# Prefetching the adaLN modulation weight units and the branch projection units one step ahead, with the modulation columns redistributed over the phases

A Trainium2 kernel in Tile, reviewed for correctness before it was run.

## The reference

~~~python
import jax, jax.numpy as jnp
from jax import lax
import numpy as np
D_MODEL = 1024
BATCH = 1
SEQ = 1024
DEPTH = 1
CHUNK = 128
GM_GROUPS = 8
GM_WIDTH = 512
GM_GROUP_DIM = GM_WIDTH // GM_GROUPS
N_HEADS = 8
N_KV_HEADS = 2
HEAD_DIM = 64
Q_PER_KV = N_HEADS // N_KV_HEADS
Q_WIDTH = N_HEADS * HEAD_DIM
KV_WIDTH = N_KV_HEADS * HEAD_DIM
WINDOW = 128
BLOCK = 128
N_BRANCH = 2
D_FF = ((-(-8 * D_MODEL // 3) + 255) // 256) * 256
IN_WIDTH = 2 * GM_WIDTH + Q_WIDTH + 2 * KV_WIDTH + N_BRANCH * D_MODEL
N_MOD = 6
EPS = 1e-6
NEG_INF = -1e30
kernel_name = "hybrid_gmlp_swa_alibi_adaln_encoder"
def rmsnorm(x, gain):
    xf = x.astype(jnp.float32)
    y = xf * lax.rsqrt(jnp.mean(xf * xf, axis=-1, keepdims=True) + EPS)
    return (y * gain.astype(jnp.float32)).astype(x.dtype)
def alibi_slopes():
    h = jnp.arange(1, N_HEADS + 1, dtype=jnp.float32)
    return jnp.exp2(-8.0 * h / N_HEADS)
def gmlp_branch(u, v, v_gain, w_s, b_s):
    b, s, _ = u.shape
    u = jax.nn.gelu(u)
    v = rmsnorm(jax.nn.gelu(v), v_gain)
    v = v.reshape(b, s // CHUNK, CHUNK, GM_GROUPS, GM_GROUP_DIM)
    mixed = jnp.einsum('gts,bnsgc->bntgc', w_s, v) + b_s.T[None, None, :, :, None]
    return u * mixed.reshape(b, s, GM_WIDTH)
def window_attention_branch(q, k, v, q_gain, k_gain, sink):
    b, s, _ = q.shape
    nb = s // BLOCK
    q = rmsnorm(q.reshape(b, s, N_HEADS, HEAD_DIM), q_gain)
    k = rmsnorm(k.reshape(b, s, N_KV_HEADS, HEAD_DIM), k_gain)
    v = v.reshape(b, s, N_KV_HEADS, HEAD_DIM)
    qb = q.reshape(b, nb, BLOCK, N_KV_HEADS, Q_PER_KV, HEAD_DIM)
    def band(t):
        tp = jnp.pad(t, ((0, 0), (BLOCK, BLOCK), (0, 0), (0, 0)))
        tp = tp.reshape(b, nb + 2, BLOCK, N_KV_HEADS, HEAD_DIM)
        return jnp.concatenate([tp[:, :-2], tp[:, 1:-1], tp[:, 2:]], axis=2)
    kb, vb = band(k), band(v)
    logits = jnp.einsum('bnqkgd,bnskd->bnkgqs', qb, kb).astype(jnp.float32) * (HEAD_DIM ** -0.5)
    qi = jnp.arange(BLOCK)[:, None]
    kj = jnp.arange(3 * BLOCK)[None, :]
    dist = jnp.abs(kj - BLOCK - qi)
    kpos = jnp.arange(nb)[:, None] * BLOCK - BLOCK + jnp.arange(3 * BLOCK)[None, :]
    valid = (dist <= WINDOW)[None] & ((kpos >= 0) & (kpos < s))[:, None, :]
    slopes = alibi_slopes().reshape(N_KV_HEADS, Q_PER_KV)
    bias = -slopes[:, :, None, None] * dist.astype(jnp.float32)[None, None]
    logits = jnp.where(valid[None, :, None, None], logits + bias[None, None], NEG_INF)
    sink_logit = jnp.broadcast_to(
        sink.astype(jnp.float32).reshape(1, 1, N_KV_HEADS, Q_PER_KV, 1, 1),
        logits.shape[:-1] + (1,))
    probs = jax.nn.softmax(jnp.concatenate([logits, sink_logit], axis=-1), axis=-1)[..., :-1]
    out = jnp.einsum('bnkgqs,bnskd->bnqkgd', probs.astype(vb.dtype), vb)
    return out.reshape(b, s, Q_WIDTH)
def hybrid_layer(x, c, w_ada, b_ada, norm1_g, w_in, gm_v_g, gm_w_s, gm_b_s,
                 q_norm_g, k_norm_g, attn_sink, w_a, w_b, w_o, norm2_g,
                 w_ffn_in, w_ffn_out):
    mod = jax.nn.silu(c) @ w_ada + b_ada
    sh1, sc1, gt1, sh2, sc2, gt2 = jnp.split(mod[:, None, :], N_MOD, axis=-1)
    h = rmsnorm(x, norm1_g) * (1.0 + sc1) + sh1
    z = h @ w_in
    cuts = np.cumsum([GM_WIDTH, GM_WIDTH, Q_WIDTH, KV_WIDTH, KV_WIDTH, D_MODEL]).tolist()
    u, v, q, k, va, gate_a, gate_b = jnp.split(z, cuts, axis=-1)
    a_out = gmlp_branch(u, v, gm_v_g, gm_w_s, gm_b_s) @ w_a
    b_out = window_attention_branch(q, k, va, q_norm_g, k_norm_g, attn_sink) @ w_b
    merged = jax.nn.sigmoid(gate_a) * a_out + jax.nn.sigmoid(gate_b) * b_out
    x = x + gt1 * (merged @ w_o)
    h2 = rmsnorm(x, norm2_g) * (1.0 + sc2) + sh2
    f_gate, f_up = jnp.split(h2 @ w_ffn_in, 2, axis=-1)
    x = x + gt2 * ((jax.nn.silu(f_gate) * f_up) @ w_ffn_out)
    return x
def setup_inputs(seed: int = 0) -> dict:
    key = jax.random.key(seed)
    ks = jax.random.split(key, 20)
    f32 = jnp.float32
    def nrm(k, shape, scale):
        return jax.random.normal(k, shape, f32) * scale
    def gain(k, shape):
        return 1.0 + 0.02 * jax.random.normal(k, shape, f32)
    L, D = DEPTH, D_MODEL
    return {
        "x": nrm(ks[0], (BATCH, SEQ, D), 1.0),
        "c": nrm(ks[1], (BATCH, D), 1.0),
        "w_ada": nrm(ks[2], (L, D, N_MOD * D), 0.5 * D ** -0.5),
        "b_ada": nrm(ks[3], (L, N_MOD * D), 0.02),
        "norm1_g": gain(ks[4], (L, D)),
        "w_in": nrm(ks[5], (L, D, IN_WIDTH), D ** -0.5),
        "gm_v_g": gain(ks[6], (L, GM_WIDTH)),
        "gm_w_s": nrm(ks[7], (L, GM_GROUPS, CHUNK, CHUNK), CHUNK ** -0.5),
        "gm_b_s": gain(ks[8], (L, GM_GROUPS, CHUNK)),
        "q_norm_g": gain(ks[9], (L, HEAD_DIM)),
        "k_norm_g": gain(ks[10], (L, HEAD_DIM)),
        "attn_sink": nrm(ks[11], (L, N_HEADS), 0.5),
        "w_a": nrm(ks[12], (L, GM_WIDTH, D), GM_WIDTH ** -0.5),
        "w_b": nrm(ks[13], (L, Q_WIDTH, D), Q_WIDTH ** -0.5),
        "w_o": nrm(ks[14], (L, D, D), D ** -0.5),
        "norm2_g": gain(ks[15], (L, D)),
        "w_ffn_in": nrm(ks[16], (L, D, 2 * D_FF), D ** -0.5),
        "w_ffn_out": nrm(ks[17], (L, D_FF, D), D_FF ** -0.5),
    }
def reference(x, c, w_ada, b_ada, norm1_g, w_in, gm_v_g, gm_w_s, gm_b_s,
              q_norm_g, k_norm_g, attn_sink, w_a, w_b, w_o, norm2_g,
              w_ffn_in, w_ffn_out):
    for l in range(DEPTH):
        x = hybrid_layer(x, c, w_ada[l], b_ada[l], norm1_g[l], w_in[l], gm_v_g[l],
                         gm_w_s[l], gm_b_s[l], q_norm_g[l], k_norm_g[l], attn_sink[l],
                         w_a[l], w_b[l], w_o[l], norm2_g[l], w_ffn_in[l], w_ffn_out[l])
    return x
_drawn_inputs = setup_inputs
def setup_inputs(seed=0):
    import zlib
    import numpy as np
    out = dict(_drawn_inputs(seed))
    spreads = {}
    factors = {'b_ada': 2.792,
     'norm1_g': 8.0,
     'gm_v_g': 8.0,
     'gm_b_s': 8.0,
     'q_norm_g': 8.0,
     'k_norm_g': 8.0,
     'attn_sink': 8.0,
     'norm2_g': 8.0}
    for name, (base, spread) in spreads.items():
        noise = np.random.default_rng([zlib.crc32(name.encode()), seed]).standard_normal(out[name].shape)
        drawn = base * np.exp(spread * noise) if base else spread * noise
        out[name] = __import__('jax').numpy.asarray(drawn.astype(out[name].dtype))
    for name, factor in factors.items():
        out[name] = (out[name] * factor).astype(out[name].dtype)
    return out
~~~

## The kernel before

This version passed the check below.

Parts that the change does not touch are left out, as marked.

~~~python
from contextlib import ExitStack
import concourse.bass as bass
import concourse.tile as tile
from concourse import mybir
from concourse.masks import make_identity
from concourse._compat import with_exitstack
F32 = mybir.dt.float32
F32R = mybir.dt.float32r
BF16 = mybir.dt.bfloat16
AF = mybir.ActivationFunctionType
ALU = mybir.AluOpType
AX = mybir.AxisListType
PSUM = bass.MemoryType.PSUM
P = 128
D = 1024
S = 1024
KT = D // P
HALF = 512
NT = HALF // P
NB = S // P
GW = 512
GROUPS = 8
HD = 64
NH = 8
NKV = 2
QPK = NH // NKV
DFF = 2816
NF = DFF // P
EPS = 1e-6
NEG = -1e30
UNIT = 1024
FA, FB, FC = 2, 1, 4
@with_exitstack
def kernel_body(
# ... lines 35 to 49 left out
    w_s: bass.AP,
    w_ab: bass.AP,
    w_o: bass.AP,
    w_gate: bass.AP,
# ... lines 54 to 56 left out
):
# ... lines 58 to 70 left out
    V, A, G, T = (Engine(e) for e in (nc.vector, nc.scalar, nc.gpsimd, nc.tensor))
    pool = lambda name, bufs=1, **kw: tc.tile_pool(name=name, bufs=bufs, **kw)
# ... lines 73 to 78 left out
    dram = ctx.enter_context(tc.tile_pool(name="dram", bufs=1, space=bass.MemoryType.DRAM))
# ... lines 80 to 86 left out
    def mm_bank():
        return psum.tile([P, 512], F32, tag="mm", name=nm("mm"))
    def at_bank():
        return psum.tile([P, 512], F32, tag="at", name=nm("at"))
    def tmp(dt=F32):
        return t2.tile([P, 512], dt, tag="t2", name=nm("t2"))
    def stream(tag):
        return t2.tile([P, 512], F32, tag=tag, name=nm(tag), bufs=2)
    def midt(dt, shape):
        return mid.tile([P, 2048], dt, tag="mid", name=nm("mid")).rearrange(
            "p (a b) -> p a b", a=shape
        )
    def hid():
        return hpool.tile([P, 2048], F32R, tag="h", name=nm("h")).rearrange(
# ... lines 101 to 103 left out
    def jt(dt, shape):
        return jpools[0].tile([P, 2048], dt, tag="j", name=nm("j")).rearrange(
            "p (a b) -> p a b", a=shape
        )
    def sm(n, name):
        return small.tile([P, n], F32, tag=name, name=nm(name))
# ... lines 110 to 113 left out
    def after(ins, prev):
        if prev is not None:
            tc.add_manual_dep(
# ... lines 117 to 120 left out
    def raw_unit(src):
        r = wpool.tile([P, UNIT], F32, tag="raw", name=nm("raw"))
        load(r, src)
        return r
    def unit(src, eng=None, raw=None):
        r = raw if raw is not None else raw_unit(src)
        h = wpool.tile([P, UNIT], F32R, tag="wh", name=nm("wh"))
        l = wpool.tile([P, UNIT], F32R, tag="wl", name=nm("wl"))
        A.copy(h, r)
        (eng or V).tensor_tensor(l, r, h.bitcast(F32), op=ALU.subtract)
        return h, l
    def mm3(out, a, b, first, last):
        T.matmul(out, a[0], b[0], start=first, stop=False)
        T.matmul(out, a[0], b[1], start=False, stop=False)
        T.matmul(out, a[1], b[0], start=False, stop=last)
    ident = const.tile([P, P], F32, tag="ident", name="ident")
    make_identity(nc, ident)
    identr = const.tile([P, P], F32R, tag="identr", name="identr")
    V.tensor_copy(identr, ident)
    ones = const.tile([P, P], F32, tag="ones", name="ones")
    V.memset(ones, 1.0)
    zeros = const.tile([P, P], F32R, tag="zeros", name="zeros")
    V.tensor_scalar(zeros, ones, 0.0, None, op0=ALU.mult)
    nhalf = const.tile([P, 16], F32, tag="nhalf", name="nhalf")
    V.memset(nhalf, -0.5)
    epsc = const.tile([P, 1], F32, tag="epsc", name="epsc")
    V.memset(epsc, EPS)
    cc = const.tile([P, 72], F32, tag="cc", name="cc")
    bada, g1c, g2c, bsT = cc[:, :48], cc[:, 48:56], cc[:, 56:64], cc[:, 64:72]
    badap = const.tile([P, 48], F32, tag="badap", name="badap")
    def load_cond():
        crow = wpool.tile([P, UNIT], F32, tag="raw", name="crow")[0:1, :]
# ... lines 153 to 155 left out
    def silu_rows(crow):
        pcs = [at_bank() for _ in range(2)]
        for i, pc in enumerate(pcs):
            T.matmul(pc, ones[0:1, :], crow[:, i * 512 : (i + 1) * 512], start=True, stop=True)
        return pcs
    def silu_cond(pcs):
        for i, pc in enumerate(pcs):
            A.activation(silu_c[:, i * 512 : (i + 1) * 512], pc, AF.Silu)
    mod = const.tile([P, 48], F32, tag="mod", name="mod")
    acc_mod = const.tile([P, 48], F32, tag="acc_mod", name="acc_mod")
    SH1, SC1, GT1, SH2, SC2, GT2 = (8 * i for i in range(6))
    def ada_dot(r, col):
        V.scalar_tensor_tensor(
            out=r, in0=r, scalar=1.0, in1=silu_c, op0=ALU.mult, op1=ALU.mult,
            accum_out=acc_mod[:, col : col + 1],
        )
    def ada_end(col, gain=None):
        o = mod[:, col : col + 1]
        if gain is None:
            V.tensor_scalar(o, acc_mod[:, col : col + 1], bada[:, col : col + 1],
                            0.5 if GT1 <= col < SH2 else 1.0, op0=ALU.add, op1=ALU.mult)
        else:
            V.scalar_tensor_tensor(
                out=o, in0=acc_mod[:, col : col + 1], scalar=badap[:, col : col + 1],
                in1=gain, op0=ALU.add, op1=ALU.mult,
            )
    def ada_pair(k):
# ... lines 183 to 185 left out
    x1d = dram.tile([D, S], F32, tag="x1d", name="x1d")
    NP = NF // 2
    wS = dram.tile([NP, P, 4 * HALF], F32, tag="wS", name="wS")
    tA = dram.tile([NP, P, 4 * HALF], F32, tag="tA", name="tA")
    tB = dram.tile([NP, P, 4 * HALF], F32, tag="tB", name="tB")
    rows_d = lambda n, name, w=HALF: dram.tile([n, P, w], F32, tag=name, name=name)
# ... lines 192 to 196 left out
    silu_c = cpool.tile([P, D], F32, tag="c", name="silu_c")
    rows = apool.tile([P, GW + 2 * HD + NH], F32, tag="rows", name="rows")
    vgain, gq, gk = rows[:, :GW], rows[:, GW : GW + HD], rows[:, GW + HD : GW + 2 * HD]
    sinkb = rows[:, GW + 2 * HD :]
    gqk = apool.tile([P, HD], F32, tag="gqk", name="gqk")
    nsink = apool.tile([P, NH], F32, tag="nsink", name="nsink")
    bias = apool.tile([P, NH, 384], BF16, tag="bias", name="bias")
# ... lines 204 to 208 left out
    def bias_base():
        d0, d1 = tmp()[:, :384], tmp()[:, :384]
        G.iota(d0, pattern=[[1, 384]], base=-P, channel_multiplier=-1,
               allow_small_or_imprecise_dtypes=True)
        V.tensor_scalar(d1, d0, -1.0, None, op0=ALU.mult)
        V.tensor_tensor(d0, d0, d1, op=ALU.max)
# ... lines 215 to 222 left out
    kbuf = apool.tile([P, 2, NKV, 5 * P], F32R, tag="kbuf", name="kbuf")
    def open_bank(bank, one, zero):
        T.matmul(bank, zero, one.unsqueeze(1).to_broadcast([P, 4, P]), start=True, stop=False)
    def rstd(sums, n, r):
        ms = sm(5, "ms")
        V.tensor_scalar(ms[:, :n], sums, 1.0 / D, EPS, op0=ALU.mult, op1=ALU.add)
        G.tensor_tensor(r[:, :n], ms[:, :n], nhalf[:, :n], op=ALU.pow)
    def col_rstd(ss, n, r):
        pt = at_bank()
        for i in range(n):
            T.matmul(pt[:, i : i + 1], ss[:, i * P : (i + 1) * P], ones[:, 0:1], start=True, stop=True)
        rstd(pt[:, :n], n, r)
    def spread(r, n):
        bc = at_bank()
        for i in range(n):
            T.matmul(bc[:, i * P : (i + 1) * P], r[:, i : i + 1].to_broadcast([P, P]), ident,
                     start=True, stop=True)
        return bc[:, : n * P]
    def ss_tile():
        return small.tile([P, 640], F32, tag="ss", name=nm("ss"), bufs=1)
    rcol = [const.tile([P, 5], F32, tag=f"rcol{i}", name=f"rcol{i}") for i in range(4)]
# ... lines 244 to 257 left out
    def split(src, dh, dl, eng=None):
        A.copy(dh, src)
        (eng or V).tensor_tensor(dl, src, dh.bitcast(F32), op=ALU.subtract)
    def kv_norms(banks, n):
        ms = sm(10, "kms")
# ... lines 263 to 276 left out
    def v_tile(ps):
        vt = attp.tile([P, 2, P], F32R, tag="vt", name=nm("vt"), bufs=5)
# ... lines 279 to 312 left out
    def q_split(q):
        q3 = q.rearrange("p (h d) -> p h d", d=HD)
        out = []
        for g in range(2):
            qg = q3[:, g * 4 : g * 4 + 4, :]
            qhl = attp.tile([P, 512], F32R, tag="pt", name=nm("qhl"), bufs=6)
# ... lines 319 to 334 left out
    def scores(b, koff, kv, qs):
# ... lines 336 to 340 left out
        for j in range(QPK):
            h = kv * QPK + j
            ps = at_bank()
            T.matmul(ps[:, :n], qs[:, h, :], kbuf[:, 0, kv, kc], start=True, stop=False)
            T.matmul(ps[:, :n], qs[:, h, :], kbuf[:, 1, kv, kc], start=False, stop=True)
            lb = attp.tile([P, 384], F32, tag="lb", name=nm("lb"), bufs=8)[:, :n]
            V.tensor_tensor_reduce(
# ... lines 348 to 365 left out
    def transposed(lbs):
        pts = []
        for c in range(0, lbs[0].shape[-1], P):
# ... lines 369 to 371 left out
            pH = attp.tile([P, 512], F32R, tag="pt", name=nm("pH"), bufs=6)
            pL = attp.tile([P, 512], F32R, tag="pt", name=nm("pL"), bufs=6)
# ... lines 374 to 391 left out
    EARLY = 6
    Q = HALF
    firsts, raw2 = {}, []
    def first_unit(i):
        r = raw_unit(w_gate[EARLY - 2 + i])
        h, l = (firsts[p][:, i * UNIT : (i + 1) * UNIT] for p in range(2))
        A.copy(h, r)
        V.tensor_tensor(l, r, h.bitcast(F32), op=ALU.subtract)
        return h, l
    halo_v = {}
    x1B = []
    h2 = [None, None]
    h2m = []
    h_next = []
    early = []
    sums = []
    ada_queue = (
        [(GT1 + i, None) for i in range(8)]
        + [(SC2 + i, g2c[:, i : i + 1]) for i in range(8)]
        + [(SH2 + i, None) for i in range(8)]
        + [(GT2 + i, None) for i in range(8)]
    )
    def ada_next(n):
        for _ in range(n):
            if ada_queue:
                col, gain = ada_queue.pop(0)
                ada_dot(raw_unit(w_ada2[col - GT1]), col)
                ada_end(col, gain)
    def x_rows(hf, k):
        return xT[k * P : (k + 1) * P, hf * HALF : (hf + 1) * HALF]
    def flat(t):
        return t.rearrange("p a b -> p (a b)")
    def added(dst, src):
        V.tensor_tensor(dst, dst, src, op=ALU.add)
    next_x = {}
    def x_square(i):
        if i == 0:
            next_x["ms"] = sm(8, "xms")
        t, c = i // 2, i % 2
        xk = stream("hs")
        load(xk, xr[t * P : (t + 1) * P, c * 512 : (c + 1) * 512])
        A.activation(xk, xk, AF.Square, accum_out=next_x["ms"][:, i : i + 1])
    def x_rstd():
        m = next_x["ms"].rearrange("p (t c) -> p t c", c=2)
        s = sm(4, "xs4")
        V.tensor_tensor(s, m[:, :, 0], m[:, :, 1], op=ALU.add)
        rstd(s, NT, rcol[1])
    shd = const.tile([P, 8], F32, tag="shd", name="shd")
# ... lines 440 to 482 left out
    def gate_prep_a(d):
        raws[d] = raw_unit(w_ga[d]), raw_unit(w_gb[d])
        gunits[d] = [unit(None, V, raws[d][0])]
    def gate_prep_b(d):
# ... lines 487 to 492 left out
    def gate_prep_c(d):
        r, s1 = raws.pop(d)
        added(r[:, :Q], s1)
        added(r[:, Q:], r[:, :Q])
# ... lines 497 to 500 left out
    GSTEP = ((0, 0, "B11", 0), (1, 0, "T3", 1), (0, 1, "B21", 0), (2, 0, "N2", 2),
             (1, 1, "T4", 1), (3, 0, "T1", 2), (2, 1, "B22", 2))
    def gate_step(d, i):
# ... lines 504 to 508 left out
        for k in range(4):
            ks = slice(part * Q + k * P, part * Q + (k + 1) * P)
            for j, (p, q) in enumerate(((0, 0), (0, 1), (1, 0))):
                T.matmul(bank, w[p][:, ks], t[q][:, k, :], start=first and k + j == 0,
                         stop=k == 3 and j == 2, skip_group_check=True)
    gate_t, base_t, branch_t = {}, {}, {}
    def gate_evict(d, i):
        bank, g, c = acc[d, GSTEP[i][3]], gate_t.get(d), base_t.get(d)
        if i == 0:
            base_t[d] = stream("xs")
            A.copy(base_t[d], bank)
            gate_t[d] = midt(F32, 4)
        elif i == 2:
            A.activation(g[:, 0, :], bank, AF.Tanh, scale=0.5)
        else:
# ... lines 524 to 530 left out
    def gating(d, hf=None, out=None):
# ... lines 532 to 535 left out
        for h in range(2) if hf is None else (hf,):
            o = g[:, 2 * h, :] if out is None or h else out
            V.tensor_tensor(o, g[:, 2 * h, :], g[:, 2 * h + 1, :], op=ALU.add)
            if out is None or h:
                store(md[h][d], o)
    def half(hf):
        base = hf * NT
        koff = 0 if hf == 0 else NT - 1
        if hf == 0:
            in_order[0] = True
            xt = [midt(F32, 1) for _ in range(3)]
            xt = [xt[k // 3][:, 0, k % 3 * 640 : (k % 3 + 1) * 640] for k in range(KT)]
# ... lines 548 to 554 left out
            r = ada_pair(0)
            wq0, wk0 = raw_unit(w_q[0]), raw_unit(w_kv[0])
            cond = silu_rows(crow)
            ss = ss_tile()
# ... lines 559 to 570 left out
            for i in range(NT + 1):
                T.matmul(total[:, i : i + 1], ss[:, i * P : (i + 1) * P], ones[:, 0:1], start=True,
                         stop=True)
            root = sm(5, "ms")
            A.activation(root, total[:, : NT + 1], AF.Sqrt, scale=1.0 / D, bias=epsc)
            ada_dot(r[:, 0, :], SC1)
            ada_end(SC1, g1c[:, 0:1])
            ada_dot(r[:, 1, :], SH1)
            V.reciprocal(rcol[0], root)
            wq = unit(None, V, wq0)
            wk = [wpool.tile([P, UNIT], F32R, tag=x, name=nm(x)) for x in ("wh", "wl")]
            A.copy(wk[0], wk0)
            r = ada_pair(1)
            ada_dot(r[:, 0, :], SC1 + 1)
            rb = ss_tile()
            A.copy(rb[:, :HALF], spread(rcol[0], NT))
# ... lines 587 to 600 left out
        for k in range(KT):
            if hf == 0:
# ... lines 603 to 607 left out
                V.scalar_tensor_tensor(out=x, in0=x, scalar=mod[:, SC1 + k : SC1 + k + 1], in1=rb,
                                       op0=ALU.mult, op1=ALU.mult)
                ada_end(SH1 + k)
                A.activation(hH[k // 4][:, k % 4, :], x[:, :HALF], AF.Identity, bias=sh)
                if k == 0:
                    V.tensor_tensor(wk[1], wk0, wk[0].bitcast(F32), op=ALU.subtract)
                A.activation(h4, x[:, HALF:], AF.Identity, bias=sh)
                A.activation(x[:, HALF:], x[:, HALF:], AF.Identity, bias=sh)
                G.tensor_tensor(hl4[:, KT + k, :], x[:, HALF:], h4.bitcast(F32), op=ALU.subtract)
                if 0 < k < KT - 1:
                    ada_dot(r[:, 0, :], SC1 + k + 1)
                V.scalar_tensor_tensor(out=hL[k // 4][:, k % 4, :], in0=x[:, :HALF], scalar=sh,
                                       in1=hH[k // 4][:, k % 4, :].bitcast(F32),
                                       op0=ALU.add, op1=ALU.subtract)
                if k < KT - 1:
                    ada_end(SC1 + k + 1, g1c[:, k + 1 : k + 2])
                    ada_dot(r[:, 1, :], SH1 + k + 1)
                store(x0d[k], x[:, :HALF])
                if k == 7:
                    for i in range(2):
                        x_square(i)
            else:
                if k == 0:
                    wq, wk = early.pop(0), early.pop(0)
                if k in (2, 4, 6):
                    ada_next(1)
            if k == 4:
                wk = unit(w_kv[1], V)
            if k % 2 == 1 and k < KT - 1:
                wq_next = unit(w_q[(k + 1) // 2], V)
            sts = [(hH[k // 4][:, k % 4, t * P : (t + 1) * P], hL[k // 4][:, k % 4, t * P : (t + 1) * P])
                   for t in range(NT)]
            ksts = sts + [(hl4[:, k, :], hl4[:, KT + k, :])] if hf == 0 else sts[1:]
            oq, ok = (k % 2) * 512, (k % 4) * 256
            q_parts = [(qps[t], sts[t], wq, oq, 512, True, True) for t in range(NT)]
            k_parts = [(kps[t], ksts[t], wk, ok, 256, hf == 1 or t == 4, hf == 1 or t % 2 or t == 4)
                   for t in range(nkv)]
            for group in ((q_parts, k_parts) if k == 4 else (q_parts + k_parts,)):
                for e in range(2):
                    for ps, st, w, o, n, first, last in group:
                        if e == 0:
                            T.matmul(ps, st[0], w[0][:, o : o + n], start=k == 0 and first, stop=False)
                            T.matmul(ps, st[0], w[1][:, o : o + n], start=False, stop=False)
                        else:
                            T.matmul(ps, st[1], w[0][:, o : o + n], start=False,
                                     stop=bool(k == KT - 1 and last))
            if k % 2 == 1 and k < KT - 1:
                wq = wq_next
# ... lines 656 to 663 left out
        wvs = [unit(w_v[0], V)]
        in_order[0] = True
        qraw = midt(F32, 4)
        for t in range(NT):
            (V.tensor_copy if t % 2 else A.copy)(qraw[:, t, :], qps[t])
        kraw, banks = [], []
        for b in range(3):
            w = 512 if hf == 0 and b < 2 else 256
            r = attp.tile([P, 512], F32, tag="pt", name=nm("kraw"), bufs=6)
# ... lines 673 to 682 left out
        srcs = [w_u[k] for k in range(4)] + [w_gb[0], w_ga[0], w_gb[1], w_ga[1], w_s]
        srcs += [w_ab[0], w_ab[1]]
        units = []
        ups = []
        gates0 = []
        due = [0]
        def prepare(eng=G):
            if srcs:
                units.append(unit(srcs.pop(0), eng))
        def begin_unit():
            r = raw_unit(srcs.pop(0))
            h, l = (wpool.tile([P, UNIT], F32R, tag=x, name=nm(x)) for x in ("wh", "wl"))
            A.copy(h, r)
# ... lines 696 to 710 left out
        def u_filler(k, ts):
            wu = units[k // 2]
            if not ups:
                ups.extend(mm_bank() for _ in range(NT))
            o = (k % 2) * 512
# ... lines 716 to 732 left out
        def fill(n):
            for _ in range(n):
                if fillers:
                    f = fillers.pop(0)
                    f[0](*f[1:])
        if hf == 0:
# ... lines 739 to 761 left out
            def x_low(k):
                hi, lo = (t[k // 4][:, k % 4, :] for t in h_next)
                V.scalar_tensor_tensor(out=lo, in0=xks.pop(k),
                                       scalar=mod[:, SH1 + k : SH1 + k + 1],
                                       in1=hi.bitcast(F32), op0=ALU.add, op1=ALU.subtract)
# ... lines 767 to 778 left out
        kdt = mid.tile([P, 2048], F32, tag="mid", name=nm("kd")).rearrange(
# ... lines 780 to 879 left out
        for gp in range(GROUPS // 2):
            pg = at_bank()
            for e in range(2):
                g = 2 * gp + e
                wc = slice(g * P, (g + 1) * P)
                mm3(pg[:, e * 256 : (e + 1) * 256], (ws[0][:, wc], ws[1][:, wc]),
                    (vH[:, g, :], vL[:, g, :]), True, True)
            for e in range(2):
                g = 2 * gp + e
                uu = ut[:, :, g * HD : (g + 1) * HD]
                V.scalar_tensor_tensor(
                    out=uu, in0=pg[:, e * 256 : (e + 1) * 256].rearrange("p (n d) -> p n d", d=HD),
                    scalar=bsT[:, g : g + 1], in1=uu, op0=ALU.add, op1=ALU.mult,
                )
        def gate_act(pg):
            sg = tmp()
            A.activation(sg, pg, AF.Tanh, scale=0.5)
            return sg
        sgs = [gate_act(pg) for pg in gates0]
        prepare()
        for ct in range(4):
            pt = at_bank()
            for t in range(NT):
                T.transpose(pt[:, t * P : (t + 1) * P], ut[:, t, ct * P : (ct + 1) * P], ident)
            split(pt, gH[:, ct, :], gL[:, ct, :])
        gates = sgs
        wab = units[9:11]
        abr = []
        def x_low_unit(i):
            early.append(unit((w_q[0], w_kv[0])[i], V))
        jobs = []
        if hf == 0:
            x_spread()
            x_load(0)
            x_load(1)
            jobs.extend((k, lambda k=k: x_mod(k)) for k in range(KT))
            jobs.append((7, lambda: x_mod(KT)))
        else:
            apool_ctx.close()
            jpools.append(ffn_ctx.enter_context(pool("j", 6, reuse_waits="tile")))
            kinds = (lambda: midt(F32R, 4)), (lambda: jt(F32R, 4)), hid
            blk["B22"] = (hH[1], hL[1])
            chunk = [block_load(0)]
            def block_job(k, part):
                block_sums(k, part, chunk[0], kinds)
                if part and k < 3:
                    chunk[0] = block_load(k + 1)
            jobs.extend((2 * k + p, lambda k=k, p=p: block_job(k, p)) for k in range(4) for p in range(2))
        for d in range(KT):
            in_order[0] = d < 2
            if d == 0:
                abr.append(raw_unit(w_ab[2]))
            elif d + 1 < KT:
                wab.append(unit(None, V, abr.pop(0)))
                if d + 2 < KT:
                    abr.append(raw_unit(w_ab[d + 2]))
            else:
                if hf == 0:
                    x_low_unit(0)
                    x_low_unit(1)
                else:
                    gate_prep_a(2)
                    gate_prep_b(2)
            ms = []
            for br, t in ((1, (oH, oL)), (0, (gH, gL))):
                pb = mm_bank()
                for k in range(4):
                    kc = slice(br * Q + k * P, br * Q + (k + 1) * P)
                    mm3(pb, (wab[d][0][:, kc], wab[d][1][:, kc]), (t[0][:, k, :], t[1][:, k, :]),
                        k == 0, k == 3)
                if d < 2:
                    sg = gates.pop(0)
                    V.scalar_tensor_tensor(out=sg, in0=sg, scalar=1.0, in1=pb, op0=ALU.add,
                                           op1=ALU.mult)
                    ms.append(sg)
                else:
                    c = tmp()
                    A.copy(c, pb)
                    j = 2 * hf + br
                    store(pd[d][:, j * Q : (j + 1) * Q], c)
            if d < 2:
                V.tensor_tensor(ms[0], ms[0], ms[1], op=ALU.add)
                store(md[hf][d], ms[0])
            in_order[0] = False
            while jobs and jobs[0][0] <= d:
                jobs.pop(0)[1]()
            if hf == 0 or d in (1, 3, 5):
                ada_next(1 + (hf == 0 and d in (2, 5)))
    half(0)
    half(1)
    m0 = []
    def m_tiles(kind):
        return [(kind(F32R, 4), kind(F32R, 4)) for _ in range(2)]
    m_src = {}
    def m_load(m, hf, k, t=None):
        m_src[k] = t = stream("hs") if t is None else t
        load(t, md[hf][k])
    def m_split(m, k):
        h, l = (x[:, k % 4, :] for x in m[k // 4])
        split(m_src.pop(k), h, l)
    branch_load(2)
    for d in range(2, KT):
        last = d == KT - 1
        gate_step(d, 0)
        gate_evict(d, 0)
        if d > 2:
            gate_step(d - 1, 6)
        gate_prep_c(d)
        if d > 2:
            gate_evict(d - 1, 6)
        gate_step(d, 1)
        gate_evict(d, 1)
        gate_step(d, 2)
        gate_evict(d, 2)
        if d > 2:
            if last:
                m0.extend(m_tiles(midt))
                for k in range(2):
                    m_load(m0, 0, k)
                m_src[6] = tmp()
                gating(d - 1, None, m_src[6])
            else:
                gating(d - 1)
        if not last:
            branch_load(d + 1)
        gate_step(d, 3)
        gate_evict(d, 3)
        if not last:
            gate_prep_a(d + 1)
        else:
            wo_next = unit(w_o[0])
            for k in (0, 1):
                m_split(m0, k)
                m_load(m0, 0, k + 2)
        gate_step(d, 4)
        gate_evict(d, 4)
        if not last:
            gate_prep_b(d + 1)
        else:
            m_split(m0, 6)
            for k in (2, 3):
                m_split(m0, k)
                m_load(m0, 0, k + 2)
            m_src[7] = tmp()
            gating(d, 0, m_src[7])
        gate_step(d, 5)
        gate_evict(d, 5)
    for k in (4, 5, 7):
        m_split(m0, k)
    gate_step(KT - 1, 6)
    gate_evict(KT - 1, 6)
    gating(KT - 1, 1)
    m = m0
    for hf in range(2):
        if hf == 1:
            h2[0] = [[hid(), hid()], [hid(), hid()]]
            x1B.extend([midt(F32, 4), midt(F32, 4)])
            h2m.extend([midt(F32, 4), midt(F32, 4)])
            for part in range(2):
                firsts[part] = flat(jt(F32R, 4))
        ss = ss_tile()[:, :HALF]
        def mod2(d):
            xk = stream("hs")
            load(xk, x1d[d * P : (d + 1) * P, :HALF])
            hi, lo = (t[d // 4][:, d % 4, :] for t in h2[0])
            modulate(xk, rb, d, SC2, SH2, hi, lo, h2m[d // 4][:, d % 4, :])
        for d in range(KT):
            wo = wo_next
            if d < KT - 1:
                wo_next = unit(w_o[d + 1])
            elif hf == 0:
                wo_next = unit(w_o[0])
            else:
                raw1 = raw_unit(w_gate[1])
                raw2.append(raw_unit(w_gate[2]))
            if hf == 1 and d == 6:
                early.append(unit(w_gate[0], V))
# ... lines 1057 to 1066 left out
            if hf == 1:
                if d == 0:
                    col_rstd(sums[0], NT, rcol[2])
                elif d == 1:
                    rb = spread(rcol[2], NT)
                if d:
                    mod2(d - 1)
            x1 = tmp() if hf == 0 else x1B[d // 4][:, d % 4, :]
            V.scalar_tensor_tensor(out=x1, in0=pw, scalar=mod[:, GT1 + d : GT1 + d + 1], in1=xk,
                                   op0=ALU.mult, op1=ALU.add)
            sumsq(x1, d == 0, ss)
            store(x1d[d * P : (d + 1) * P, hf * HALF : (hf + 1) * HALF], x1)
            if hf == 0:
                if d == 0:
                    m1 = m_tiles(jt)
                else:
                    m_split(m1, d - 1)
                m_load(m1, 1, d)
                if d == KT - 1:
                    m_split(m1, d)
                ada_next(2)
            if hf == 1 and d == KT - 1:
                mod2(d)
                early.append(unit(None, V, raw1))
        in_order[0] = False
        sums.append(ss)
        if hf == 0:
            m = m1
    assert not ada_queue
    def fpt(name):
        return jt(F32R, 4)
    B11, B21 = ((h2[0][0][q], h2[0][1][q]) for q in range(2))
    T1, T2 = ((fpt(f"{n}h"), fpt(f"{n}l")) for n in ("tt1", "tt2"))
    def split_low(src, h, l):
        V.tensor_tensor(l, src, h.bitcast(F32), op=ALU.subtract)
    def split2(src, h, l):
        A.copy(h, src)
        split_low(src, h, l)
    def pool_dma(dst, src):
# ... lines 1106 to 1108 left out
    def wtiles(n=UNIT):
        h = wpool.tile([P, UNIT], F32R, tag="wh", name=nm("wh"))
        l = wpool.tile([P, UNIT], F32R, tag="wl", name=nm("wl"))
        return h[:, :n], l[:, :n]
    RG, RU, U = {}, {}, {}
    def gate_raw(f):
        r = wpool.tile([P, UNIT], F32, tag="raw", name=nm("raw"))
# ... lines 1116 to 1126 left out
    def prep(f, u, part):
        g, r = RG[f], RU.get(f)
        if part == 0:
            if u == 1:
                V.tensor_tensor(ws[:, Q:], r[:, :Q], r[:, Q:], op=ALU.add)
                V.scalar_tensor_tensor(out=ws[:, :Q], in0=ws[:, Q:], scalar=-1.0, in1=g[:, :Q],
                                       op0=ALU.mult, op1=ALU.subtract)
            elif u == 2:
                V.tensor_tensor(ws[:, Q:], g[:, :Q], r[:, :Q], op=ALU.add)
                V.tensor_tensor(ws[:, :Q], g[:, Q:], ws[:, :Q], op=ALU.subtract)
# ... lines 1137 to 1145 left out
    STEPS = ((0, 0, "B11", "a", True), (0, 1, "B21", "b", True), (1, 0, "T2", "a", False),
             (1, 1, "T1", "c", True), (2, 1, "T3", "a", False), (2, 0, "B22", "c", False),
             (3, 0, "T4", "a", False))
    BLK = {"B11": B11, "B21": B21, "T1": T1, "T2": T2}
    banks, keep, hidden = {}, {}, {}
    def product(f, i):
# ... lines 1152 to 1157 left out
        for k in range(4):
# ... lines 1159 to 1161 left out
            for j, (p, q) in enumerate(((h, x), (h, y), (l, x))):
                T.matmul(o, p, q, start=first and k + j == 0, stop=k == 3 and j == 2,
                         skip_group_check=True)
    def plain_row(f):
        o = banks[f, "x"] = at_bank()
# ... lines 1167 to 1173 left out
    def hidden_tiles(f):
        e, t = divmod(f, 2)
        if e not in hidden:
            hidden[e] = [mid.tile([P, 2048], F32, tag="mid", name=nm("hid"))]
# ... lines 1178 to 1181 left out
    def evict(f, i):
        a, b, c = (banks.get((f, x)) for x in "abc")
        e, t = divmod(f, 2)
        if i == 0:
            keep[f, "s"] = stream("hs") if f in (4, 5) else tmp()
            A.copy(keep[f, "s"], a)
        elif i == 1:
            s = keep[f, "s"]
            V.tensor_tensor(s, b, s, op=ALU.add)
            A.activation(s, s, AF.Silu)
        elif i == 2:
            keep[f, "v"] = tmp() if f == 1 else stream("xs")
            A.copy(keep[f, "v"], a)
        elif i == 3:
            keep[f, "c"] = stream("xs")
            A.copy(keep[f, "c"], c)
        elif i == 4:
            V.tensor_tensor(keep[f, "c"], a, keep[f, "c"], op=ALU.add)
        elif i == 5:
            v = keep[f, "v"]
            V.tensor_tensor(v, c, v, op=ALU.add)
            A.activation(v, v, AF.Silu)
        else:
            o = hidden_tiles(f)
            if (f, 3) not in PLAIN:
                V.scalar_tensor_tensor(out=o[0], in0=a, scalar=-1.0, in1=keep[f, "s"],
                                       op0=ALU.mult, op1=ALU.mult)
# ... lines 1209 to 1211 left out
    def run_later(n):
        for _ in range(n):
            if later:
                later.pop(0)()
    def hidden_sums(f):
        e, t = divmod(f, 2)
        if t == 0:
            hidden[e].append(mid.tile([P, 2048], F32, tag="mid", name=nm("hid")))
# ... lines 1220 to 1233 left out
    def load_out(e):
        wo_raw[e] = mid.tile([P, 2048], F32, tag="mid", name=nm("wo"))
# ... lines 1236 to 1245 left out
    SHA = lambda k: mod[:, SH2 + k : SH2 + k + 1]
    chain = []
    def scaled(x, k, col, rb):
        V.scalar_tensor_tensor(out=x[:, k, :], in0=x[:, k, :], scalar=mod[:, SC2 + col : SC2 + col + 1],
                               in1=rb, op0=ALU.mult, op1=ALU.mult)
    def low(src, t, k):
# ... lines 1252 to 1280 left out
    def chain_rest():
# ... lines 1282 to 1288 left out
        for name, q in (("T3", 0), ("B22", None), ("T4", 1)):
            for k in range(4):
                if q is None:
                    chain.append(lambda k=k: (k or new_block("B22"), b22_low(k)))
                    continue
                chain.append(lambda k=k, q=q, name=name: (k or new_block(name), t34_sum(q, k)))
                if k:
                    chain.append(lambda k=k, q=q, name=name:
                                 low(h2m[q][:, k - 1, :], BLK[name], k - 1))
            if q is not None:
                chain.append(lambda q=q, name=name: low(h2m[q][:, 3, :], BLK[name], 3))
    def run_chain(n):
        for _ in range(n):
            if chain:
                chain.pop(0)()
    PLAIN = ((0, 3),)
    order = [(f, u) for f in range(NF) for u in range(1 if f < EARLY else 0, 4) if (f, u) not in PLAIN]
    steps = [(f, i) for f in range(NF) for i in range(2 if f < EARLY else 0, 7 if f else 6)]
    place = {fu: n for n, fu in enumerate(order)}
# ... lines 1308 to 1319 left out
    OUT = (
        (lambda e: out_row(e, 0, 0), blk(tA, 0), 1, True),
        (lambda e: out_row(e, 1, 0), blk(tA, 2), 1, False),
        (blk(wS, 1), blk(tB, 2), 0, True),
        (lambda e: out_row(e, 1, 1), blk(tB, 3), 0, False),
        (blk(wS, 3), blk(tB, 0), 1, True),
        (blk(wS, 0), blk(tB, 1), 1, False),
        (blk(wS, 2), blk(tA, 3), 1, False),
# ... lines 1328 to 1331 left out
    def fetch(n):
        if n < len(work):
            i, e = work[n]
            if outp:
                r = outp[0].tile([P, UNIT], F32, tag="raw2", name=nm("raw2"))
            else:
                r = wpool.tile([P, UNIT], F32, tag="raw", name=nm("raw"))
# ... lines 1339 to 1341 left out
    def split_step(n):
        if n < len(work):
            if n % 5 < 3:
                ready[n] = wtiles()
            else:
                ready[n] = [outp[0].tile([P, UNIT], F32R, tag=f"o{x}", name=nm(f"o{x}"), bufs=2)
                            for x in "hl"]
            split2(raws[n], *ready[n])
    with tc.manual_schedule():
        U[4, 0], U[5, 0], U[0, 0], U[1, 0] = early
        buf = mid.tile([P, 2048], F32, tag="mid", name=nm("ws"))
        ws, ups = buf[:, :UNIT], (buf[:, UNIT:], cpool.tile([P, UNIT], F32, tag="c", name="ru"))
# ... lines 1354 to 1396 left out
        for f, i in steps:
# ... lines 1398 to 1400 left out
            u = place[f, STEPS[i][0]]
            copies = f and i in (0, 2, 3) or f < 2 and i in (4, 5)
            if copies:
                evict(f, i)
            prepare(u + 2, 1)
            if chain:
                run_chain(2 if (f, i) != (0, 5) else 0)
            if i == 6 or f < EARLY:
                prepare(u + 2, 1)
            if not copies:
                evict(f, i)
            if (f, i) == (0, 5):
                evict(0, 6)
            if i == 6 or (f, i) == (0, 5):
                hidden_sums(f)
            elif f > 2:
                run_later(1)
            if f >= EARLY:
# ... lines 1419 to 1442 left out
        def finish(i, d, bank):
            gt = mod[:, GT2 + d : GT2 + d + 1]
            if i == 0:
                A.copy(c1[:, d, :], bank)
            elif i == 1:
                o = acc[0][0][:, d, :]
                V.scalar_tensor_tensor(out=o, in0=bank, scalar=gt, in1=o, op0=ALU.mult, op1=ALU.add)
                put(0, 0, d)
            elif i == 2:
                V.tensor_tensor(e7[:, d, :], bank, c1[:, d, :], op=ALU.add)
            elif i == 3:
                V.tensor_tensor(e4[:, d, :], bank, c1[:, d, :], op=ALU.add)
            elif i == 4:
                V.tensor_tensor(e4[:, d, :], e4[:, d, :], bank, op=ALU.subtract)
            elif i == 5:
# ... lines 1458 to 1513 left out
def _layout(inputs):
# ... lines 1515 to 1518 left out
    def tm(w, kk):
        k, n = w.shape
        return w.reshape(k // 128 // kk, kk, 128, n).transpose(0, 2, 1, 3).reshape(-1, 128, kk * n)
    def col(v):
        return v.reshape(-1, 128).T
    a = {k: np.asarray(v) for k, v in inputs.items()}
# ... lines 1525 to 1554 left out
def kernel(**inputs):
# ... lines 1556 to 1562 left out
    for name, a in _layout(inputs).items():
        arrays[f"in_{name}_dram"] = a
        args.append(nc.dram_tensor(f"in_{name}_dram", a.shape, _mybir.dt.from_np(a.dtype), kind="ExternalInput").ap())
    args.append(nc.dram_tensor("out_0_dram", (1024, 1024), _mybir.dt.float32, kind="ExternalOutput").ap())
# ... lines 1567 to 1572 left out
~~~

## The change

The modulation columns that are not needed at once are drained from `ada_queue`. Until now each column's weight unit was loaded immediately before the dot product that used it. The change splits this into `ada_load`, which issues the load, and `ada_next`, which consumes the oldest loaded unit and starts the next load, so the DMA runs under other work. The `w_ab` units are also requested earlier, two ahead in the second half. The columns once computed in the second half's projection loop move into the gate loop, and the `w_o` loop takes fewer.

~~~diff
--- before.py
+++ after.py
@@ -410,14 +410,21 @@
         + [(SC2 + i, g2c[:, i : i + 1]) for i in range(8)]
         + [(SH2 + i, None) for i in range(8)]
         + [(GT2 + i, None) for i in range(8)]
     )
-    def ada_next(n):
-        for _ in range(n):
-            if ada_queue:
-                col, gain = ada_queue.pop(0)
-                ada_dot(raw_unit(w_ada2[col - GT1]), col)
-                ada_end(col, gain)
+    ada_ahead = []
+    def ada_load():
+        if ada_queue:
+            col, gain = ada_queue.pop(0)
+            ada_ahead.append((col, gain, raw_unit(w_ada2[col - GT1])))
+    def ada_next(more=True):
+        if not ada_ahead:
+            return
+        col, gain, r = ada_ahead.pop(0)
+        ada_dot(r, col)
+        ada_end(col, gain)
+        if more:
+            ada_load()
     def x_rows(hf, k):
         return xT[k * P : (k + 1) * P, hf * HALF : (hf + 1) * HALF]
     def flat(t):
         return t.rearrange("p a b -> p (a b)")
@@ -628,10 +635,12 @@
                         x_square(i)
             else:
                 if k == 0:
                     wq, wk = early.pop(0), early.pop(0)
-                if k in (2, 4, 6):
-                    ada_next(1)
+                if k == 1:
+                    ada_load()
+                elif k in (3, 5, 7):
+                    ada_next(k < 7)
             if k == 4:
                 wk = unit(w_kv[1], V)
             if k % 2 == 1 and k < KT - 1:
                 wq_next = unit(w_q[(k + 1) // 2], V)
@@ -903,13 +912,14 @@
                 T.transpose(pt[:, t * P : (t + 1) * P], ut[:, t, ct * P : (ct + 1) * P], ident)
             split(pt, gH[:, ct, :], gL[:, ct, :])
         gates = sgs
         wab = units[9:11]
-        abr = []
+        abr = [raw_unit(w_ab[2 + i]) for i in range(1 + hf)]
         def x_low_unit(i):
             early.append(unit((w_q[0], w_kv[0])[i], V))
         jobs = []
         if hf == 0:
+            ada_load()
             x_spread()
             x_load(0)
             x_load(1)
             jobs.extend((k, lambda k=k: x_mod(k)) for k in range(KT))
@@ -926,15 +936,13 @@
                     chunk[0] = block_load(k + 1)
             jobs.extend((2 * k + p, lambda k=k, p=p: block_job(k, p)) for k in range(4) for p in range(2))
         for d in range(KT):
             in_order[0] = d < 2
-            if d == 0:
-                abr.append(raw_unit(w_ab[2]))
-            elif d + 1 < KT:
+            if 0 < d < KT - 1:
                 wab.append(unit(None, V, abr.pop(0)))
-                if d + 2 < KT:
-                    abr.append(raw_unit(w_ab[d + 2]))
-            else:
+                if d + 2 + hf < KT:
+                    abr.append(raw_unit(w_ab[d + 2 + hf]))
+            elif d:
                 if hf == 0:
                     x_low_unit(0)
                     x_low_unit(1)
                 else:
@@ -962,10 +970,11 @@
                 store(md[hf][d], ms[0])
             in_order[0] = False
             while jobs and jobs[0][0] <= d:
                 jobs.pop(0)[1]()
-            if hf == 0 or d in (1, 3, 5):
-                ada_next(1 + (hf == 0 and d in (2, 5)))
+            if hf == 0:
+                for i in range(1 + (d in (2, 5))):
+                    ada_next(d < KT - 1)
     half(0)
     half(1)
     m0 = []
     def m_tiles(kind):
@@ -976,8 +985,9 @@
         load(t, md[hf][k])
     def m_split(m, k):
         h, l = (x[:, k % 4, :] for x in m[k // 4])
         split(m_src.pop(k), h, l)
+    ada_load()
     branch_load(2)
     for d in range(2, KT):
         last = d == KT - 1
         gate_step(d, 0)
@@ -1023,14 +1033,16 @@
             m_src[7] = tmp()
             gating(d, 0, m_src[7])
         gate_step(d, 5)
         gate_evict(d, 5)
+        ada_next(not last)
     for k in (4, 5, 7):
         m_split(m0, k)
     gate_step(KT - 1, 6)
     gate_evict(KT - 1, 6)
     gating(KT - 1, 1)
     m = m0
+    ada_load()
     for hf in range(2):
         if hf == 1:
             h2[0] = [[hid(), hid()], [hid(), hid()]]
             x1B.extend([midt(F32, 4), midt(F32, 4)])
@@ -1083,9 +1095,11 @@
                     m_split(m1, d - 1)
                 m_load(m1, 1, d)
                 if d == KT - 1:
                     m_split(m1, d)
-                ada_next(2)
+                ada_next()
+                if d > 2:
+                    ada_next()
             if hf == 1 and d == KT - 1:
                 mod2(d)
                 early.append(unit(None, V, raw1))
         in_order[0] = False
~~~

## The check

The check is the build for the chip, then a run in the instruction-level simulator with its race detector on. The run must end, and the outputs must be finite and agree with the reference within bounds. The ways it can end:

A. it passes
B. a data race: two accesses to the same memory (SBUF, PSUM or DRAM) that nothing orders, a PSUM bank conflict among them
C. a semaphore race: a wait that different increments can meet, or an increment or clear that is not ordered with a wait and can change what the wait sees
D. deadlock or hang: instructions wait on each other for ever, whether the build finds the cycle, the simulator stops, or the run times out
E. NaN or inf turns up in an output or on the way
F. wrong values: finite, but they differ from the reference by more than the check allows
G. a read of memory that was never written or still holds another tile's data, or an access out of bounds
H. the build refuses the kernel: no space, an operand or instruction that the hardware rules do not allow, or a check of the builder such as low-precision accumulation
I. the chip stops the program with an error

## The review, before the run

**Column count.** The queue holds 4 × 8 = 32 columns, and every column must be both loaded and consumed. The closing `assert not ada_queue` checks loads only.

- `half(0)`: one `ada_load()`, then ten `ada_next` calls (eight trips, plus one extra at d = 2 and d = 5). The first nine reload and the one at d = 7 does not. That is 10 loaded and 10 consumed.
- `half(1)`: a load at k = 1, then `ada_next(k < 7)` at k = 3, 5, 7. That is 3 and 3, total 13.
- Gate loop: a load before `branch_load(2)`, then `ada_next(not last)` for d = 2..7. That is 6 and 6, total 19.
- `w_o` loop, hf = 0: a load, then 8 + 5 = 13 `ada_next` calls. The queue has 12 left after the first load, so 12 calls reload and the last finds it empty. Total 32.

`ada_ahead` is empty at each phase boundary and at the end, so no column is lost and `if not ada_ahead: return` never skips one.

**Columns against their readers.** Queue order is GT1, SC2, SH2, GT2.

- GT1 finishes inside `half(0)`. Its reader `mod[:, GT1 + d : GT1 + d + 1]` is in the `w_o` loop.
- SC2 now ends in the gate loop at d = 4 instead of in `half(1)`. Its visible readers are `mod2`, called only with hf = 1, and the later FFN chain.
- SH2 has 3 columns before the `w_o` loop, then 4, 5, 6, 8 after d = 0..3. The old code had 2, 4, 6, 8, so no reader there sees a column later than before.
- GT2 takes the last eight at d = 4..7, before the FFN `finish` reads it.

The 0.5 factor and the gain travel with the column tuple. The arithmetic is unchanged.

**`raw` slots.** This is the place that deserves the least trust, because the bufs of `wpool` are in left-out lines. Each modulation unit now stays live from its load to its dot. Live raws in code order:

- `half(0)` projection loop: one `abr` and one modulation unit, 2. At d = 7 it is the modulation unit plus one `x_low_unit` raw, 2.
- `half(1)` k loop: one modulation unit plus one unit being split, 2.
- `half(1)` projection loop: two `abr` and no modulation unit, 2. The old code also reached 2 here.
- Gate loop: the pair from `gate_prep_a(d + 1)` plus one modulation unit, 3. The old peak was 2.
- `w_o` loop: one `w_o` raw plus one modulation unit, 2.

With three slots the code order is itself a feasible schedule. Three raws (`crow`, `wq0`, `wk0`) were already requested together at the start.

With only two slots the gate loop would still have an exit. `in_order[0] = False` is set at the end of every projection trip, and no visible line sets it again before that loop. `ada_dot` depends only on its own load, the constant `silu_c` and its accumulator column, so it can be issued early and free its slot. First writes of the tag stay in code order, so no later unit overtakes.

**`w_ab` indexing.**

- hf = 0: `abr` starts as [2] and appends `d + 2` for d = 1..5. It pops 2..7 at d = 1..6.
- hf = 1: it starts as [2, 3] and appends `d + 3` for d = 1..4. It also pops 2..7.
- In both halves `wab[d]` is the right unit and `abr` is empty at d = 7. `elif d:` does nothing at d = 0 and keeps the d = 7 branch.

**Checked and safe.**

- Reuse in flight: `ada_dot` writes its product back into the raw tile in place. The next load of that slot is ordered by Tile's release of the tile, as before.
- PSUM: no bank, matmul flag or accumulation group is touched.
- Space: no new tag, pool or buffer count, so SBUF use is unchanged.
- Split tiles: the order of `wh`/`wl` requests is unchanged.
- Indices: `w_ada2[col - GT1]` stays within 0..31.
- Semaphores: all come from Tile, with none written by hand.

Remaining risk lies in left-out lines: a hidden setting of `in_order`, a hidden holder of `raw` slots, or an early reader of SC2.

A 88%, B 1%, C 1%, D 5%, E 0.5%, F 2%, G 1%, H 1%, I 0.5%.

Forecast: A

## The result

The version passed the check.

## An earlier try

An earlier version of this change read memory that it had not written, or went out of bounds:

~~~text
RuntimeError: Attempt to read data for sbuf tensor mod_98 (id: 14) accessed memory that's partially uninitialized
~~~

From that version to this one:

~~~diff
--- before.py
+++ after.py
@@ -1006,20 +1006,18 @@
                 m0.extend(m_tiles(midt))
                 for k in range(2):
                     m_load(m0, 0, k)
                 m_src[6] = tmp()
                 gating(d - 1, None, m_src[6])
             else:
                 gating(d - 1)
         if not last:
             branch_load(d + 1)
-        if d in (2, 3, 4):
-            ada_next()
         gate_step(d, 3)
         gate_evict(d, 3)
         if not last:
             gate_prep_a(d + 1)
         else:
             wo_next = unit(w_o[0])
             for k in (0, 1):
                 m_split(m0, k)
                 m_load(m0, 0, k + 2)
@@ -1093,19 +1091,19 @@
             if hf == 0:
                 if d == 0:
                     m1 = m_tiles(jt)
                 else:
                     m_split(m1, d - 1)
                 m_load(m1, 1, d)
                 if d == KT - 1:
                     m_split(m1, d)
                 ada_next()
-                if d == 3:
+                if d > 2:
                     ada_next()
             if hf == 1 and d == KT - 1:
                 mod2(d)
                 early.append(unit(None, V, raw1))
         in_order[0] = False
         sums.append(ss)
         if hf == 0:
             m = m1
     assert not ada_queue
~~~

## Which parts matter

Each of these was run through the same check:

- the change without its part at lines 632 to 907 (from `if k in (2, 4, 6):`) of the kernel before: was refused by the build ("IndexError: pop from empty list /   line 1580, in kernel: kernel_body(tc, *args) /   line 975, in kernel_body: half(0)")
- the change without its part at lines 912 to 936 (from `x_spread()`) of the kernel before: was refused by the build ("AssertionError:  /   line 1583, in kernel: kernel_body(tc, *args) /   line 1110, in kernel_body: assert not ada_queue")

## Why

The pass rests on each of the 32 modulation columns being loaded, dotted and written to `mod` before its reader. The phases of the new code give these counts:

- `half(0)`: one `ada_load()` and ten `ada_next` calls, the last without a reload. That is 10 columns.
- `half(1)`: a load at k = 1 and calls at k = 3, 5, 7. That is 3, total 13.
- Gate loop: one load and six `ada_next(not last)` calls. That is 6, total 19.
- `w_o` loop with hf = 0: one load, then 8 calls and 5 more under `if d > 2:`. That is 13, total 32.

There is no spare call in the last phase. It makes 13 loads for 13 dots, and the last reload finds the queue empty.

The earlier try decides how thin this margin is. It had an extra `ada_next()` at d = 2, 3, 4 of the gate loop, so that loop consumed 9 and the total before the `w_o` loop was 22. The `w_o` loop then had `if d == 3:` and made 8 + 1 = 9 calls.

The first load and nine reloads brought the loads to 32, but only 31 dots were made. The column left over is the last in the queue, GT2 + 7. Its unit sat in `ada_ahead`, and `ada_end` never wrote its column of `mod`. `assert not ada_queue` stayed silent because the queue was empty. The run then failed with "Attempt to read data for sbuf tensor mod_98 (id: 14) accessed memory that's partially uninitialized". The message does not name the column; the count does. Its reader is `V.tensor_scalar(ngt, mod[:, GT2 + 4 : GT2 + 8], -1.0, None, op0=ALU.mult)`, in the left-out lines.

The run without lines 912 to 936 shows the other side of that assertion. It drops the `ada_load()` of `half(0)`, so `ada_next` there meets `if not ada_ahead: return` ten times. The later phases load 3 + 6 + 14 = 23 columns, 9 stay in the queue, and `assert not ada_queue` stops the build. A column never loaded trips this assertion at build time; a column loaded but never dotted does not.

Column order also holds. After the gate loop, GT1 and SC2 are complete and SH2 has three columns. SH2 completes at d = 3 of the `w_o` loop's first half, before the hf = 1 calls of `mod2`.

The `w_ab` units depend on two places agreeing: `abr = [raw_unit(w_ab[2 + i]) for i in range(1 + hf)]` and the loop that no longer appends at d = 0. The run without lines 632 to 907 brings back `abr = []` and fails in `half(0)` with "pop from empty list". The list is empty when `abr.pop(0)` runs at d = 1. That part also holds the k-loop change, which acts only when hf = 1, so this run says nothing about it.

The opposite mismatch would request `w_ab[2]` twice and shift the later weights. The second part-run contains it but stopped at the assertion, so its effect on the values was not seen.

The in-place product of `ada_dot` overwrites the `raw` tile. The next load of that slot waits for the tile's release, which Tile derives from its accessors.

The evidence does not settle how many `raw` slots there are. The pass shows only that they suffice with one modulation unit held beside the gate pair.

## On a chip

No run on a chip is shown. The code makes `ada_end` read a column of `acc_mod` right after `ada_dot` wrote it on the same engine. The Trainium skill's "VectorE: DVE Perf Modes" page says such a read can be stale without a semaphore, so the chip result rests on the wait that Tile places there, as it did before the change.

## The review in hindsight

The review was right. The deciding step was the column count by phase, 10 + 3 + 6 + 13 = 32, together with the remark that "The closing `assert not ada_queue` checks loads only." That is the hole through which the earlier try fell: 32 loads, 31 dots, a silent assertion. Counting loads and dots separately, down to "12 calls reload and the last finds it empty", separates the two versions.

The `w_ab` trace was also sound. It checked the initial list against the pops at d = 1..6 in both halves, and the run that restores `abr = []` fails where that trace says the first pop is.

One step stays unproven. The argument that the gate loop "would still have an exit" with only two slots assumes that `in_order[0] = False` lets `ada_dot` be issued before the work ahead of it. The pass does not confirm it, since the slot count is not shown. The forecast needed it only if there are two slots, and the review listed the left-out lines as its remaining risk.

## What to carry to other kernels

When a loop that loads and uses is split into a load ahead and a later use, count loads and uses separately over every phase, down to the last item. An assertion that the request queue is empty proves only the loads; here a version with 32 loads and 31 uses passed it and failed on an unwritten column. Check as well that the list filled ahead and the loop that pops it were changed together, because here the changed loop without the filled list failed at the first pop.
